# A change to a kernel

A Trainium2 kernel in Tile. Each change is traced through the code before it is run; then its result is given, and at the end why.

## The inputs

From the reference program:

~~~python
D_MODEL = 2048
BATCH = 1
SEQ = 256
DEPTH = 2
N_A_LAYERS = DEPTH // 2
N_B_LAYERS = DEPTH - N_A_LAYERS
CHUNK = 128
A_EXPAND = 2
A_WIDTH = A_EXPAND * D_MODEL
A_GROUPS = 8
A_GROUP_DIM = A_WIDTH // A_GROUPS
B_HEADS = 16
B_HEAD_DIM = D_MODEL // B_HEADS
B_WIDTH = B_HEADS * B_HEAD_DIM
Q_BLOCK = 128
DN_ALPHA = (2.0 * DEPTH) ** 0.25
DN_BETA = (8.0 * DEPTH) ** -0.25
LN_EPS = 1e-5
kernel_name = "yoco_gmlp_stickbreaking_deepnorm"
_drawn_inputs = setup_inputs
def setup_inputs(seed: int = 0) -> dict:
    key = jax.random.key(seed)
    ks = jax.random.split(key, 16)
    f32 = jnp.float32
    x = jax.random.normal(ks[0], (BATCH, SEQ, D_MODEL), f32)
    a_w_in = jax.random.normal(ks[1], (N_A_LAYERS, D_MODEL, 3 * A_WIDTH), f32) * D_MODEL ** -0.5
    a_b_in = 0.02 * jax.random.normal(ks[2], (N_A_LAYERS, 3 * A_WIDTH), f32)
    a_vln_g = 1.0 + 0.02 * jax.random.normal(ks[3], (N_A_LAYERS, A_WIDTH), f32)
    a_vln_b = 0.02 * jax.random.normal(ks[4], (N_A_LAYERS, A_WIDTH), f32)
    a_w_s = jax.random.normal(ks[5], (N_A_LAYERS, A_GROUPS, CHUNK, CHUNK), f32) * CHUNK ** -0.5
    a_b_s = 1.0 + 0.02 * jax.random.normal(ks[6], (N_A_LAYERS, A_GROUPS, CHUNK), f32)
    a_w_out = jax.random.normal(ks[7], (N_A_LAYERS, A_WIDTH, D_MODEL), f32) * (A_WIDTH ** -0.5 * DN_BETA)
    kv_w = jax.random.normal(ks[8], (D_MODEL, 2 * B_WIDTH), f32) * D_MODEL ** -0.5
    b_w_in = jax.random.normal(ks[9], (N_B_LAYERS, D_MODEL, 2 * B_WIDTH), f32) * D_MODEL ** -0.5
    b_w_out = jax.random.normal(ks[10], (N_B_LAYERS, B_WIDTH, D_MODEL), f32) * (B_WIDTH ** -0.5 * DN_BETA)
    ln_g = 1.0 + 0.02 * jax.random.normal(ks[11], (DEPTH, D_MODEL), f32)
    ln_b = 0.02 * jax.random.normal(ks[12], (DEPTH, D_MODEL), f32)
    return {"x": x, "a_w_in": a_w_in, "a_b_in": a_b_in, "a_vln_g": a_vln_g, "a_vln_b": a_vln_b,
            "a_w_s": a_w_s, "a_b_s": a_b_s, "a_w_out": a_w_out, "kv_w": kv_w,
            "b_w_in": b_w_in, "b_w_out": b_w_out, "ln_g": ln_g, "ln_b": ln_b}
def setup_inputs(seed=0):
    import zlib
    import numpy as np
    out = dict(_drawn_inputs(seed))
    spreads = {}
    factors = {'a_b_in': 8.0, 'a_vln_g': 8.0, 'a_vln_b': 8.0, 'a_b_s': 8.0}
    for name, (base, spread) in spreads.items():
        noise = np.random.default_rng([zlib.crc32(name.encode()), seed]).standard_normal(out[name].shape)
        drawn = base * np.exp(spread * noise) if base else spread * noise
        out[name] = __import__('jax').numpy.asarray(drawn.astype(out[name].dtype))
    for name, factor in factors.items():
        out[name] = (out[name] * factor).astype(out[name].dtype)
    return out
~~~

## The kernel

This version passes the check below.

~~~python
from contextlib import ExitStack
import concourse.bass as bass
import concourse.tile as tile
from concourse import mybir
from concourse.masks import make_identity
from concourse._compat import with_exitstack
F32 = mybir.dt.float32
F32R = mybir.dt.float32r
AF = mybir.ActivationFunctionType
ALU = mybir.AluOpType
PSUM = bass.MemoryType.PSUM
P = 128
D = 2048
S = 256
NTOK = S // P
AW = 4096
G = 8
NT = 512
KD = D // P
KA = AW // P
HEADS = 16
HPT = NT // P
ALPHA = 4.0 ** 0.25
EPS = 1e-5
SCALE = float(P) ** -0.5
CK = 2
WB = 5
TAIL = 7
WARM = 8
@with_exitstack
def trunk_kernel(ctx, tc, x, xT, w_in, b_in, vln_g, vln_b, w_sT, b_sT, w_out, kv_w, bw_in, bw_out, ln_g, ln_b, out):
    nc = tc.nc
    const = ctx.enter_context(tc.tile_pool(name="const", bufs=1))
    wraw = ctx.enter_context(tc.tile_pool(name="wraw", bufs=5))
    wspl = ctx.enter_context(tc.tile_pool(name="wspl", bufs=WB))
    big = ctx.enter_context(tc.tile_pool(name="big", bufs=20))
    bcp = ctx.enter_context(tc.tile_pool(name="bcp", bufs=3))
    small = ctx.enter_context(tc.tile_pool(name="small", bufs=4))
    ps_acc = ctx.enter_context(tc.tile_pool(name="ps_acc", bufs=4, space=PSUM))
    ps_aux = ctx.enter_context(tc.tile_pool(name="ps_aux", bufs=4, space=PSUM))
    uid = [0]
    def nm(s):
        uid[0] += 1
        return f"{s}_{uid[0]}"
    def big_tile(shape, dt, s):
        return big.tile(shape, dt, tag="big", name=nm(s))
    def aux(s):
        return ps_aux.tile([P, NT], F32, tag="aux", name=nm(s))
    def bcast(row, q=nc.gpsimd):
        t = bcp.tile([P, NT], F32, tag="bc", name=nm("bc"))
        q.dma_start(t, row.partition_broadcast(P))
        return t
    def split(hi, lo, src):
        nc.scalar.copy(hi, src)
        nc.vector.tensor_tensor(out=lo, in0=src, in1=hi.bitcast(F32), op=ALU.subtract)
    def mm3(acc, ah, al, bh, bl, start, stop, **kw):
        nc.tensor.matmul(acc, lhsT=ah, rhs=bh, start=start, stop=False, **kw)
        nc.tensor.matmul(acc, lhsT=ah, rhs=bl, start=False, stop=False, **kw)
        nc.tensor.matmul(acc, lhsT=al, rhs=bh, start=False, stop=stop, **kw)
    ident = const.tile([P, P], F32, name="ident")
    make_identity(nc, ident)
    zrow = big_tile([P, NT], F32, "zrow")
    nc.vector.memset(zrow, 0.0)
    eps_t = const.tile([P, 1], F32, name="eps_t")
    nc.vector.memset(eps_t, EPS)
    lut = small.tile([P, 1], F32, tag="lut", name="lut", bufs=1)
    nc.scalar.activation(lut, eps_t, AF.Gelu_apprx_tanh)
    wz = big_tile([P, NT], F32R, "wz")
    nc.vector.tensor_copy(wz, zrow)
    warm = aux("warm")
    for i in range(WARM):
        nc.tensor.matmul(warm, lhsT=wz[:, 0:P], rhs=wz, start=(i == 0), stop=(i == WARM - 1))
    xTh = const.tile([P, KD, S], F32R, name="xTh")
    xTl = const.tile([P, KD, S], F32R, name="xTl")
    def load_chunk(wv, c, col0, spill=False, ahead=None):
        r = wraw.tile([P, CK, NT], F32, tag="raw", name=nm("raw"))
        src = wv[:, c * CK : (c + 1) * CK, col0 : col0 + NT]
        if not ahead:
            nc.sync.dma_start(r, src)
        if spill:
            wh, wl = big_tile([P, CK, NT], F32R, "wh"), big_tile([P, CK, NT], F32R, "wl")
        else:
            wh = wspl.tile([P, CK, NT], F32R, tag="wh", name=nm("wh"))
            wl = wspl.tile([P, CK, NT], F32R, tag="wl", name=nm("wl"))
        if ahead:
            for j in range(CK):
                ahead(j - CK)
                nc.sync.dma_start(r[:, j, :], src[:, j, :])
                split(wh[:, j, :], wl[:, j, :], r[:, j, :])
        else:
            split(wh, wl, r)
        return wh, wl
    def gemm(w, col0, nk, stat, evac, tail=0, head=0, ahead=None, halves=False):
        accs = [ps_acc.tile([P, NT], F32, tag="acc", name=nm("acc")) for _ in range(NTOK)]
        wv = w.rearrange("(k p) n -> p k n", p=P)
        nch = nk // CK
        wh, wl = [None] * nch, [None] * nch
        def load(c):
            halve = halves and c == 0
            if ahead and not halve:
                ahead(c)
            wh[c], wl[c] = load_chunk(wv, c, col0, spill=nch - tail <= c < nch - WB, ahead=ahead if halve else None)
        def use(c, toks):
            for j in range(CK):
                k = c * CK + j
                sh, sl = stat(k)
                for tok in toks:
                    ts = slice(tok * P, (tok + 1) * P)
                    mm3(accs[tok], sh[:, ts], sl[:, ts], wh[c][:, j, :], wl[c][:, j, :],
                        start=(k == 0), stop=(k == nk - 1))
        both = list(range(NTOK))
        for c in range(head):
            load(c)
            use(c, [0])
        for c in range(head):
            use(c, [1])
        for c in range(head, nch - tail):
            load(c)
            use(c, both)
        for c in range(nch - tail, nch):
            load(c)
            use(c, [0])
        if tail:
            evac(0, accs[0])
            for c in range(nch - tail, nch):
                use(c, [1])
            evac(1, accs[1])
        else:
            for tok in both:
                evac(tok, accs[tok])
    def rsqrt_var(mv, s):
        ve = small.tile([P, 1], F32, tag="ve", name=nm("ve"))
        nc.vector.tensor_scalar(out=ve, in0=mv[:, 1:2], scalar1=EPS, scalar2=None, op0=ALU.add)
        sd = small.tile([P, 1], F32, tag="sd", name=nm("sd"))
        nc.scalar.activation(sd, ve, AF.Sqrt)
        y0 = small.tile([P, 1], F32, tag="y0", name=nm("y0"))
        nc.vector.reciprocal(y0, sd)
        t = small.tile([P, 1], F32, tag="nt", name=nm("nt"))
        nc.vector.tensor_scalar(out=t, in0=y0, scalar1=y0, scalar2=ve, op0=ALU.mult, op1=ALU.mult)
        t2 = small.tile([P, 1], F32, tag="nt2", name=nm("nt2"))
        nc.vector.tensor_scalar(out=t2, in0=t, scalar1=-0.5, scalar2=1.5, op0=ALU.mult, op1=ALU.add)
        y1 = small.tile([P, 1], F32, tag="y1", name=nm(s))
        nc.vector.tensor_tensor(out=y1, in0=y0, in1=t2, op=ALU.mult)
        return y1
    def aggregate(stats, s):
        mv = small.tile([P, 2], F32, tag="mv", name=nm("mv"))
        nc.vector.bn_aggr(mv, stats)
        return mv, rsqrt_var(mv, s)
    def ln_apply(dst, src, mv, rstd, g, b):
        nc.vector.scalar_tensor_tensor(out=dst, in0=src, scalar=mv[:, 0:1], in1=g, op0=ALU.subtract, op1=ALU.mult)
        nc.vector.scalar_tensor_tensor(out=dst, in0=dst, scalar=rstd, in1=b, op0=ALU.mult, op1=ALU.add)
    xTv = xT.rearrange("(k p) t -> p k t", p=P)
    def load_xT(a, b, q):
        xr = big_tile([P, b - a, S], F32, "xTr")
        q.dma_start(xr, xTv[:, a:b, :])
        for i in range(a, b, 2):
            e = min(i + 2, b)
            split(xTh[:, i:e, :], xTl[:, i:e, :], xr[:, i - a : e - a, :])
    def xstat(k):
        return xTh[:, k, :], xTl[:, k, :]
    def x_ahead(c):
        if c < 0:
            load_xT(c + CK, c + CK + 1, nc.scalar)
        else:
            load_xT(c * CK, (c + 1) * CK, nc.sync)
    vt = []
    vstats = const.tile([P, NTOK, G, 6], F32, name="vstats")
    for n in range(G):
        v = big_tile([P, NTOK, NT], F32, "v")
        vt.append(v)
        bias = []
        def ahead(c, n=n, bias=bias):
            if n == 0:
                x_ahead(c)
            if c == 5:
                bias.append(bcast(b_in[AW + n * NT : AW + (n + 1) * NT], nc.sync))
        def evac_v(tok, acc, v=v, bias=bias, n=n):
            nc.vector.tensor_tensor(out=v[:, tok, :], in0=acc, in1=bias[0], op=ALU.add)
            nc.scalar.activation(v[:, tok, :], v[:, tok, :], AF.Gelu_apprx_tanh)
            nc.vector.bn_stats(vstats[:, tok, n, :], v[:, tok, :])
        gemm(w_in, AW + n * NT, KD, xstat, evac_v, ahead=ahead, halves=n == 0)
    wsh = big_tile([P, G, P], F32R, "wsh")
    wsl = big_tile([P, G, P], F32R, "wsl")
    wsr = big_tile([P, G, P], F32, "wsr")
    nc.sync.dma_start(wsr, w_sT.rearrange("g s t -> s g t"))
    nc.gpsimd.affine_select(out=wsr, in_=wsr, pattern=[[0, G], [1, P]], base=0, channel_multiplier=-1,
                            compare_op=ALU.is_ge, fill=0.0)
    split(wsh, wsl, wsr)
    bs = const.tile([P, G], F32, name="bs")
    nc.sync.dma_start(bs, b_sT)
    vmv, vrs = [], []
    for tok in range(NTOK):
        m, r = aggregate(vstats[:, tok, :, :], f"vrs{tok}")
        m2 = const.tile([P, 2], F32, name=f"vmv{tok}")
        r2 = const.tile([P, 1], F32, name=f"vrstd{tok}")
        nc.vector.tensor_copy(m2, m)
        nc.vector.tensor_copy(r2, r)
        vmv.append(m2)
        vrs.append(r2)
    zTh, zTl = [], []
    for n in range(G):
        gam = bcast(vln_g[n * NT : (n + 1) * NT])
        bet = bcast(vln_b[n * NT : (n + 1) * NT])
        v = vt[n]
        vh = big_tile([P, NTOK, NT], F32R, "vh")
        vl = big_tile([P, NTOK, NT], F32R, "vl")
        for tok in range(NTOK):
            ln_apply(v[:, tok, :], v[:, tok, :], vmv[tok], vrs[tok], gam, bet)
            split(vh[:, tok, :], vl[:, tok, :], v[:, tok, :])
        u = big_tile([P, NTOK, NT], F32, "u")
        ubias = bcast(b_in[n * NT : (n + 1) * NT])
        def evac_u(tok, acc, u=u, bias=ubias, vh=vh, vl=vl, n=n):
            nc.vector.tensor_tensor(out=u[:, tok, :], in0=acc, in1=bias, op=ALU.add)
            nc.scalar.activation(u[:, tok, :], u[:, tok, :], AF.Gelu_apprx_tanh)
            mp = aux("mix")
            mm3(mp, wsh[:, n, :], wsl[:, n, :], vh[:, tok, :], vl[:, tok, :], True, True)
            nc.vector.scalar_tensor_tensor(out=u[:, tok, :], in0=mp, scalar=bs[:, n : n + 1], in1=u[:, tok, :],
                                           op0=ALU.add, op1=ALU.mult)
        gemm(w_in, n * NT, KD, xstat, evac_u)
        gt = big_tile([P, NTOK, NT], F32, "g")
        gbias = bcast(b_in[2 * AW + n * NT : 2 * AW + (n + 1) * NT])
        def evac_g(tok, acc, gt=gt, bias=gbias, u=u):
            nc.vector.tensor_tensor(out=gt[:, tok, :], in0=acc, in1=bias, op=ALU.add)
            nc.scalar.activation(gt[:, tok, :], gt[:, tok, :], AF.Silu)
            nc.vector.tensor_tensor(out=gt[:, tok, :], in0=gt[:, tok, :], in1=u[:, tok, :], op=ALU.mult)
        gemm(w_in, 2 * AW + n * NT, KD, xstat, evac_g)
        zh = big_tile([P, HPT, S], F32R, "zh")
        zl = big_tile([P, HPT, S], F32R, "zl")
        zTh.append(zh)
        zTl.append(zl)
        for half in range(2):
            tp = aux("ztp")
            for kk in range(2):
                for tok in range(NTOK):
                    c = (2 * half + kk) * P
                    nc.tensor.transpose(out=tp[:, (kk * NTOK + tok) * P : (kk * NTOK + tok + 1) * P],
                                        in_=gt[:, tok, c : c + P], identity=ident)
            hs = slice(2 * half, 2 * half + 2)
            split(zh[:, hs, :], zl[:, hs, :], tp.rearrange("p (k t) -> p k t", k=2))
    def residual_gemm(w, nk, stat, rt, layer, finish):
        stats = [small.tile([P, 4, 6], F32, tag=f"st{tok}", name=nm("st"), bufs=1) for tok in range(NTOK)]
        gb = []
        for n in range(4):
            last = n == 3
            def evac(tok, acc, n=n, last=last):
                r = rt[n][:, tok, :]
                with tc.high_priority():
                    nc.vector.scalar_tensor_tensor(out=r, in0=r, scalar=ALPHA, in1=acc, op0=ALU.mult, op1=ALU.add)
                    nc.vector.bn_stats(stats[tok][:, n, :], r)
                    if last:
                        mv, rstd = aggregate(stats[tok], "lrs")
                        finish(tok, mv, rstd, gb)
            if last:
                for m in range(4):
                    cs = slice(m * NT, (m + 1) * NT)
                    lt = big_tile([P, 2, NT], F32, "lgb")
                    g, b = lt[:, 0, :], lt[:, 1, :]
                    nc.gpsimd.dma_start(g, ln_g[layer, cs].partition_broadcast(P))
                    nc.gpsimd.dma_start(b, ln_b[layer, cs].partition_broadcast(P))
                    gb.append((g, b))
            gemm(w, n * NT, nk, stat, evac, tail=TAIL if last else 0)
    xv = x.rearrange("(c p) n -> p c n", p=P)
    rt = []
    for n in range(4):
        r = big_tile([P, NTOK, NT], F32, "r")
        nc.gpsimd.dma_start(r, xv[:, :, n * NT : (n + 1) * NT])
        rt.append(r)
    def finish1(tok, mv, rstd, gb):
        for m in range(4):
            g, b = gb[m]
            r = rt[m][:, tok, :]
            ln_apply(r, r, mv, rstd, g, b)
            tp = aux("xtp")
            for kk in range(4):
                nc.tensor.transpose(out=tp[:, kk * P : (kk + 1) * P], in_=r[:, kk * P : (kk + 1) * P], identity=ident)
            ks, ts = slice(4 * m, 4 * m + 4), slice(tok * P, (tok + 1) * P)
            split(xTh[:, ks, ts], xTl[:, ks, ts], tp.rearrange("p (k t) -> p k t", k=4))
    def zstat(k):
        return zTh[k // HPT][:, k % HPT, :], zTl[k // HPT][:, k % HPT, :]
    residual_gemm(w_out, KA, zstat, rt, 0, finish1)
    ntri = const.tile([P, P], F32R, name="ntri")
    nones = const.tile([P, P], F32R, name="nones")
    tri_f = small.tile([P, P], F32, tag="trif", name="tri_f", bufs=1)
    nc.vector.memset(tri_f, -1.0)
    nc.vector.tensor_copy(nones, tri_f)
    nc.gpsimd.affine_select(out=tri_f, in_=tri_f, pattern=[[-1, P]], base=0, channel_multiplier=1,
                            compare_op=ALU.is_ge, fill=0.0)
    nc.vector.tensor_copy(ntri, tri_f)
    att = ctx.enter_context(tc.tile_pool(name="att", bufs=1))
    SC = S + P
    zero = att.tile([P, P], F32, name="zero")
    nc.vector.memset(zero, 0.0)
    def padded(s):
        t = att.tile([P, NT], F32R, name=s)
        nc.vector.tensor_copy(t[:, 0:P], zero)
        return t
    sps = [(padded(f"sph{i}"), padded(f"spl{i}")) for i in range(2)]
    wts = [(padded(f"wth{i}"), padded(f"wtl{i}")) for i in range(HPT)]
    def scratch(s):
        return bcp.tile([P, NT], F32, tag="bc", name=nm(s))
    def diag(t):
        d = t[:, 0:S].rearrange("p (c w) -> p c w", w=P)
        nc.gpsimd.affine_select(out=d, in_=d, pattern=[[0, 2], [1, P]], base=-1, channel_multiplier=-1,
                                compare_op=ALU.is_ge, fill=0.0)
    kw = dict(skip_group_check=True)
    def gemm_T(w, col0, evac):
        accs = [ps_acc.tile([P, NT], F32, tag="acc", name=nm("acc")) for _ in range(2)]
        wv = w.rearrange("(k p) n -> p k n", p=P)
        for c in range(KD // CK):
            wh, wl = load_chunk(wv, c, col0)
            for i in range(HPT):
                o = accs[i // 2][:, (i % 2) * S : (i % 2 + 1) * S]
                for j in range(CK):
                    k = c * CK + j
                    cs = slice(i * P, (i + 1) * P)
                    mm3(o, wh[:, j, cs], wl[:, j, cs], xTh[:, k, :], xTl[:, k, :],
                        start=(k == 0 and i % 2 == 0), stop=(k == KD - 1), **kw)
        for i in range(2):
            evac(slice(2 * i, 2 * i + 2), accs[i].rearrange("p (h t) -> p h t", h=2))
    def scores(h, qT, kT):
        (qh, ql), (kh, kl) = qT, kT
        zp = aux("zp")
        mm3(zp[:, 0:S], kh[:, h, P:S], kl[:, h, P:S], qh[:, h, :], ql[:, h, :], True, False, **kw)
        mm3(zp[:, S : 2 * S], kh[:, h, 0:P], kl[:, h, 0:P], qh[:, h, :], ql[:, h, :], False, False, **kw)
        z = zp[:, P:NT]
        sp = scratch("sp")[:, 0:SC]
        nc.scalar.activation(sp, z, AF.Abs)
        nc.scalar.activation(sp, sp, AF.Exp, scale=-1.0)
        nc.scalar.activation(sp, sp, AF.Ln, bias=1.0)
        nc.vector.scalar_tensor_tensor(out=sp, in0=z, scalar=0.0, in1=sp, op0=ALU.max, op1=ALU.add)
        diag(sp)
        sph, spl = sps[h % 2]
        split(sph[:, P:NT], spl[:, P:NT], sp)
        for s_ in (sph, spl):
            nc.tensor.matmul(z, lhsT=ntri, rhs=s_[:, P:NT], start=False, stop=False, **kw)
        for s_ in (sph, spl):
            nc.tensor.matmul(zp[:, S : 2 * S], lhsT=nones, rhs=s_[:, 0:S], start=False, stop=s_ is spl, **kw)
        w = scratch("w")[:, 0:SC]
        nc.scalar.activation(w, z, AF.Exp)
        diag(w)
        wh, wl = wts[h]
        split(wh[:, P:NT], wl[:, P:NT], w)
    def weighted(i, v, sg, z2h, z2l):
        vh, vl = v
        op = aux("op")
        for hh in range(2):
            h = 2 * i + hh
            wh, wl = wts[h]
            hs = slice(h * P, (h + 1) * P)
            o = op[:, hh * S : (hh + 1) * S]
            mm3(o, vh[:, 0, hs], vl[:, 0, hs], wh[:, S:NT], wl[:, S:NT], hh == 0, False, **kw)
            mm3(o, vh[:, 1, hs], vl[:, 1, hs], wh[:, 0:S], wl[:, 0:S], False, hh == 1, **kw)
        z2 = scratch("z2").rearrange("p (h t) -> p h t", h=2)
        i2 = slice(2 * i, 2 * i + 2)
        nc.vector.tensor_tensor(out=z2, in0=op.rearrange("p (h t) -> p h t", h=2), in1=sg[:, i2, :], op=ALU.mult)
        split(z2h[:, i2, :], z2l[:, i2, :], z2)
    z2s = []
    for j in range(4):
        v = big_tile([P, NTOK, NT], F32R, "avh"), big_tile([P, NTOK, NT], F32R, "avl")
        gemm(kv_w, D + j * NT, KD, xstat, lambda tok, acc, v=v: split(v[0][:, tok, :], v[1][:, tok, :], acc),
             head=WB if j == 0 else 0)
        kT = big_tile([P, HPT, S], F32R, "kTh"), big_tile([P, HPT, S], F32R, "kTl")
        gemm_T(kv_w, j * NT, lambda i, acc, kT=kT: split(kT[0][:, i, :], kT[1][:, i, :], acc))
        qT = big_tile([P, HPT, S], F32R, "qTh"), big_tile([P, HPT, S], F32R, "qTl")
        def evac_q(i, acc, qT=qT):
            h, l = qT[0][:, i, :], qT[1][:, i, :]
            nc.scalar.mul(h, acc, SCALE)
            nc.vector.scalar_tensor_tensor(out=l, in0=acc, scalar=SCALE, in1=h.bitcast(F32), op0=ALU.mult, op1=ALU.subtract)
        gemm_T(bw_in, j * NT, evac_q)
        for h in range(HPT):
            scores(h, qT, kT)
        sg = big_tile([P, HPT, S], F32, "sg")
        gemm_T(bw_in, D + j * NT, lambda i, acc, sg=sg: nc.scalar.activation(sg[:, i, :], acc, AF.Silu))
        z2h, z2l = big_tile([P, HPT, S], F32R, "z2h"), big_tile([P, HPT, S], F32R, "z2l")
        z2s.append((z2h, z2l))
        for i in range(HPT // 2):
            weighted(i, v, sg, z2h, z2l)
    def z2stat(k):
        h, l = z2s[k // HPT]
        return h[:, k % HPT, :], l[:, k % HPT, :]
    ov = out.rearrange("(c p) n -> p c n", p=P)
    def finish2(tok, mv, rstd, gb):
        for m in range(4):
            g, b = gb[m]
            r = rt[m][:, tok, :]
            ln_apply(r, r, mv, rstd, g, b)
            nc.sync.dma_start(ov[:, tok, m * NT : (m + 1) * NT], r)
    residual_gemm(bw_out, KD, z2stat, rt, 1, finish2)
_INS = ["x", "xT", "w_in", "b_in", "vln_g", "vln_b", "w_sT", "b_sT", "w_out", "kv_w", "bw_in", "bw_out", "ln_g", "ln_b"]
def kernel(x, a_w_in, a_b_in, a_vln_g, a_vln_b, a_w_s, a_b_s, a_w_out, kv_w, b_w_in, b_w_out, ln_g, ln_b):
    import numpy as np
    import concourse.bacc as bacc
    from concourse.bass_utils import run_bass_kernel_spmd
    c = np.ascontiguousarray
    x = np.asarray(x)
    arrays = {
        "x": c(x[0]),
        "xT": c(x[0].T),
        "w_in": c(a_w_in[0]),
        "b_in": c(a_b_in[0]),
        "vln_g": c(a_vln_g[0]),
        "vln_b": c(a_vln_b[0]),
        "w_sT": c(np.asarray(a_w_s)[0].transpose(0, 2, 1)),
        "b_sT": c(np.asarray(a_b_s)[0].T),
        "w_out": c(a_w_out[0]),
        "kv_w": c(kv_w),
        "bw_in": c(b_w_in[0]),
        "bw_out": c(b_w_out[0]),
        "ln_g": c(ln_g),
        "ln_b": c(ln_b),
    }
    nc = bacc.Bacc("TRN2", target_bir_lowering=False, num_devices=1)
    args = [nc.dram_tensor(f"in_{n}", arrays[n].shape, mybir.dt.from_np(arrays[n].dtype), kind="ExternalInput").ap()
            for n in _INS]
    args.append(nc.dram_tensor("out_0", (S, D), F32, kind="ExternalOutput").ap())
    with tile.TileContext(nc, schedule_with_timeline_sim=True) as tc:
        trunk_kernel(tc, *args)
    r = run_bass_kernel_spmd(nc, [{f"in_{n}": arrays[n] for n in _INS}], core_ids=[0])
    return r.results[0]["out_0"].reshape(1, S, D)
~~~

## The check

Each version is built for the chip and then run in the instruction-level simulator with its race detector on. The run must end, and the outputs must be finite and agree with the reference within bounds. A version can fail by a data race, a semaphore race, a deadlock, NaN or inf, wrong values, a read of memory that it has not written, or a refusal by the build. The simulator fills memory that was never written with NaN and refuses most reads of bytes that still belong to an earlier tile. Tile gives a tile its slot at its first write; tiles of one tag take their slots in the order in which the code first writes them, while other ready work may be reordered; a deadlock over slots is found when the kernel is built.

## Change 1, to the kernel above

~~~diff
--- before.py
+++ after.py
@@ -25,15 +25,19 @@
 SCALE = float(P) ** -0.5
 CK = 2
 WB = 5
+HPINS = {6: (0, 1)}
 TAIL = 7
-WARM = 8
+HEAD = 7
+ACT_M = (1, 3)
+PINS = {4: (0, 1), 5: (2, 3)}
+WARM = 7
 @with_exitstack
-def trunk_kernel(ctx, tc, x, xT, w_in, b_in, vln_g, vln_b, w_sT, b_sT, w_out, kv_w, bw_in, bw_out, ln_g, ln_b, out):
+def trunk_kernel(ctx, tc, x, xT, w_in, b_in, vln_g, vln_b, w_sT, b_sT, w_out, kv_w, bw_in, bw_out, ln_g, ln_b, ln_gT, ln_bT, out):
     nc = tc.nc
     const = ctx.enter_context(tc.tile_pool(name="const", bufs=1))
     wraw = ctx.enter_context(tc.tile_pool(name="wraw", bufs=5))
     wspl = ctx.enter_context(tc.tile_pool(name="wspl", bufs=WB))
-    big = ctx.enter_context(tc.tile_pool(name="big", bufs=20))
+    big = ctx.enter_context(tc.tile_pool(name="big", bufs=26))
     bcp = ctx.enter_context(tc.tile_pool(name="bcp", bufs=3))
     small = ctx.enter_context(tc.tile_pool(name="small", bufs=4))
     ps_acc = ctx.enter_context(tc.tile_pool(name="ps_acc", bufs=4, space=PSUM))
@@ -54,9 +58,10 @@
         nc.scalar.copy(hi, src)
         nc.vector.tensor_tensor(out=lo, in0=src, in1=hi.bitcast(F32), op=ALU.subtract)
     def mm3(acc, ah, al, bh, bl, start, stop, **kw):
-        nc.tensor.matmul(acc, lhsT=ah, rhs=bh, start=start, stop=False, **kw)
+        first = nc.tensor.matmul(acc, lhsT=ah, rhs=bh, start=start, stop=False, **kw)
         nc.tensor.matmul(acc, lhsT=ah, rhs=bl, start=False, stop=False, **kw)
         nc.tensor.matmul(acc, lhsT=al, rhs=bh, start=False, stop=stop, **kw)
+        return first
     ident = const.tile([P, P], F32, name="ident")
     make_identity(nc, ident)
     zrow = big_tile([P, NT], F32, "zrow")
@@ -90,7 +95,7 @@
         else:
             split(wh, wl, r)
         return wh, wl
-    def gemm(w, col0, nk, stat, evac, tail=0, head=0, ahead=None, halves=False):
+    def gemm(w, col0, nk, stat, evac, tail=0, head=0, ahead=None, halves=False, cuts=1, after=None):
         accs = [ps_acc.tile([P, NT], F32, tag="acc", name=nm("acc")) for _ in range(NTOK)]
         wv = w.rearrange("(k p) n -> p k n", p=P)
         nch = nk // CK
@@ -99,19 +104,33 @@
             halve = halves and c == 0
             if ahead and not halve:
                 ahead(c)
-            wh[c], wl[c] = load_chunk(wv, c, col0, spill=nch - tail <= c < nch - WB, ahead=ahead if halve else None)
-        def use(c, toks):
+            wh[c], wl[c] = load_chunk(wv, c, col0, spill=nch - tail <= c < nch - WB or c < head - WB, ahead=ahead if halve else None)
+        full = [(slice(0, NT), accs[0])], [(slice(0, NT), accs[1])]
+        if cuts > 1:
+            w_ = NT // cuts
+            full = full[0], [(slice(i * w_, (i + 1) * w_), (aux("acc") if i else accs[1])[:, 0:w_]) for i in range(cuts)]
+        def use(c, toks, pieces=full):
+            first = None
             for j in range(CK):
                 k = c * CK + j
                 sh, sl = stat(k)
                 for tok in toks:
                     ts = slice(tok * P, (tok + 1) * P)
-                    mm3(accs[tok], sh[:, ts], sl[:, ts], wh[c][:, j, :], wl[c][:, j, :],
-                        start=(k == 0), stop=(k == nk - 1))
+                    for cs, acc in pieces[tok]:
+                        m = mm3(acc, sh[:, ts], sl[:, ts], wh[c][:, j, cs], wl[c][:, j, cs],
+                                start=(k == 0), stop=(k == nk - 1))
+                        first = first or m
+            return first
         both = list(range(NTOK))
         for c in range(head):
-            load(c)
-            use(c, [0])
+            if c < head - WB:
+                load(c)
+            else:
+                with tc.issue_after(after[0][0] if c < 6 else after[1][0]):
+                    load(c)
+            first = use(c, [0])
+            for m in HPINS.get(c, ()):
+                order(after[1][1][m], first)
         for c in range(head):
             use(c, [1])
         for c in range(head, nch - tail):
@@ -121,31 +140,41 @@
             load(c)
             use(c, [0])
         if tail:
-            evac(0, accs[0])
-            for c in range(nch - tail, nch):
-                use(c, [1])
-            evac(1, accs[1])
+            pins = evac(0, accs[0]) or {}
+            for cs, acc in full[1]:
+                for c in range(nch - tail, nch):
+                    first = use(c, [1], (None, [(cs, acc)]))
+                    for t in pins.get(c - (nch - tail), ()):
+                        order(t, first)
+                evac(1, acc, cs)
         else:
             for tok in both:
                 evac(tok, accs[tok])
-    def rsqrt_var(mv, s):
+    def order(*ins):
+        for a, b in zip(ins, ins[1:]):
+            tc.add_manual_dep(b.ins, a.ins.name,
+                              mybir.DependencyInfo(mybir.DependencyClass.NoSync, mybir.DependencyReason.DATA),
+                              reason="issue order")
+    def rsqrt_var(mv, s, fill=None):
         ve = small.tile([P, 1], F32, tag="ve", name=nm("ve"))
         nc.vector.tensor_scalar(out=ve, in0=mv[:, 1:2], scalar1=EPS, scalar2=None, op0=ALU.add)
         sd = small.tile([P, 1], F32, tag="sd", name=nm("sd"))
         nc.scalar.activation(sd, ve, AF.Sqrt)
         y0 = small.tile([P, 1], F32, tag="y0", name=nm("y0"))
-        nc.vector.reciprocal(y0, sd)
+        filler = fill() if fill else None
+        chain = [nc.vector.reciprocal(y0, sd)]
         t = small.tile([P, 1], F32, tag="nt", name=nm("nt"))
-        nc.vector.tensor_scalar(out=t, in0=y0, scalar1=y0, scalar2=ve, op0=ALU.mult, op1=ALU.mult)
+        chain.append(nc.vector.tensor_scalar(out=t, in0=y0, scalar1=y0, scalar2=ve, op0=ALU.mult, op1=ALU.mult))
         t2 = small.tile([P, 1], F32, tag="nt2", name=nm("nt2"))
-        nc.vector.tensor_scalar(out=t2, in0=t, scalar1=-0.5, scalar2=1.5, op0=ALU.mult, op1=ALU.add)
+        chain.append(nc.vector.tensor_scalar(out=t2, in0=t, scalar1=-0.5, scalar2=1.5, op0=ALU.mult, op1=ALU.add))
         y1 = small.tile([P, 1], F32, tag="y1", name=nm(s))
-        nc.vector.tensor_tensor(out=y1, in0=y0, in1=t2, op=ALU.mult)
-        return y1
-    def aggregate(stats, s):
+        chain.append(nc.vector.tensor_tensor(out=y1, in0=y0, in1=t2, op=ALU.mult))
+        order(*([filler] if filler else []), *chain)
+        return y1, chain[-1]
+    def aggregate(stats, s, fill=None):
         mv = small.tile([P, 2], F32, tag="mv", name=nm("mv"))
         nc.vector.bn_aggr(mv, stats)
-        return mv, rsqrt_var(mv, s)
+        return mv, *rsqrt_var(mv, s, fill and (lambda: fill(mv)))
     def ln_apply(dst, src, mv, rstd, g, b):
         nc.vector.scalar_tensor_tensor(out=dst, in0=src, scalar=mv[:, 0:1], in1=g, op0=ALU.subtract, op1=ALU.mult)
         nc.vector.scalar_tensor_tensor(out=dst, in0=dst, scalar=rstd, in1=b, op0=ALU.mult, op1=ALU.add)
@@ -190,7 +219,7 @@
     nc.sync.dma_start(bs, b_sT)
     vmv, vrs = [], []
     for tok in range(NTOK):
-        m, r = aggregate(vstats[:, tok, :, :], f"vrs{tok}")
+        m, r, _ = aggregate(vstats[:, tok, :, :], f"vrs{tok}")
         m2 = const.tile([P, 2], F32, name=f"vmv{tok}")
         r2 = const.tile([P, 1], F32, name=f"vrstd{tok}")
         nc.vector.tensor_copy(m2, m)
@@ -237,19 +266,24 @@
                                         in_=gt[:, tok, c : c + P], identity=ident)
             hs = slice(2 * half, 2 * half + 2)
             split(zh[:, hs, :], zl[:, hs, :], tp.rearrange("p (k t) -> p k t", k=2))
-    def residual_gemm(w, nk, stat, rt, layer, finish):
-        stats = [small.tile([P, 4, 6], F32, tag=f"st{tok}", name=nm("st"), bufs=1) for tok in range(NTOK)]
+    def residual_gemm(w, nk, stat, rt, layer, finish, fill=None, cuts=1):
+        groups = 3 + cuts
+        stats = [small.tile([P, groups, 6], F32, tag=f"st{tok}{cuts}", name=nm("st"), bufs=1) for tok in range(NTOK)]
         gb = []
         for n in range(4):
             last = n == 3
-            def evac(tok, acc, n=n, last=last):
-                r = rt[n][:, tok, :]
+            def evac(tok, acc, cs=slice(0, NT), n=n, last=last):
+                r = rt[n][:, tok, cs]
                 with tc.high_priority():
                     nc.vector.scalar_tensor_tensor(out=r, in0=r, scalar=ALPHA, in1=acc, op0=ALU.mult, op1=ALU.add)
-                    nc.vector.bn_stats(stats[tok][:, n, :], r)
-                    if last:
-                        mv, rstd = aggregate(stats[tok], "lrs")
-                        finish(tok, mv, rstd, gb)
+                    if last and cuts > 1 and tok == 0:
+                        for i in range(cuts):
+                            nc.vector.bn_stats(stats[tok][:, n + i, :], rt[n][:, tok, i * NT // cuts : (i + 1) * NT // cuts])
+                    else:
+                        nc.vector.bn_stats(stats[tok][:, n + cs.start * cuts // NT, :], r)
+                    if last and cs.stop == NT:
+                        mv, rstd, ins = aggregate(stats[tok], "lrs", fill and (lambda mv: fill(tok, mv, gb)))
+                        return finish(tok, mv, rstd, gb, ins)
             if last:
                 for m in range(4):
                     cs = slice(m * NT, (m + 1) * NT)
@@ -258,26 +292,52 @@
                     nc.gpsimd.dma_start(g, ln_g[layer, cs].partition_broadcast(P))
                     nc.gpsimd.dma_start(b, ln_b[layer, cs].partition_broadcast(P))
                     gb.append((g, b))
-            gemm(w, n * NT, nk, stat, evac, tail=TAIL if last else 0)
+            gemm(w, n * NT, nk, stat, evac, tail=TAIL if last else 0, cuts=cuts)
+        return gb
     xv = x.rearrange("(c p) n -> p c n", p=P)
     rt = []
     for n in range(4):
         r = big_tile([P, NTOK, NT], F32, "r")
         nc.gpsimd.dma_start(r, xv[:, :, n * NT : (n + 1) * NT])
         rt.append(r)
-    def finish1(tok, mv, rstd, gb):
+    gT = const.tile([P, KD], F32, name="gT")
+    bT = const.tile([P, KD], F32, name="bT")
+    nc.gpsimd.dma_start(gT, ln_gT)
+    nc.gpsimd.dma_start(bT, ln_bT)
+    anchor = []
+    def fill1(tok, mv, gb):
+        r = rt[0][:, tok, :]
+        return nc.vector.scalar_tensor_tensor(out=r, in0=r, scalar=mv[:, 0:1], in1=gb[0][0], op0=ALU.subtract, op1=ALU.mult)
+    def finish1(tok, mv, rstd, gb, ins):
+        last = []
+        anchor.append((ins.ins, last))
         for m in range(4):
+            r = rt[m][:, tok, :]
             g, b = gb[m]
-            r = rt[m][:, tok, :]
-            ln_apply(r, r, mv, rstd, g, b)
+            with tc.issue_after(ins.ins):
+                if m in ACT_M:
+                    nc.vector.tensor_scalar(out=r, in0=r, scalar1=mv[:, 0:1], scalar2=rstd, op0=ALU.subtract, op1=ALU.mult)
+                else:
+                    if m:
+                        nc.vector.scalar_tensor_tensor(out=r, in0=r, scalar=mv[:, 0:1], in1=g, op0=ALU.subtract, op1=ALU.mult)
+                    nc.vector.scalar_tensor_tensor(out=r, in0=r, scalar=rstd, in1=b, op0=ALU.mult, op1=ALU.add)
             tp = aux("xtp")
             for kk in range(4):
-                nc.tensor.transpose(out=tp[:, kk * P : (kk + 1) * P], in_=r[:, kk * P : (kk + 1) * P], identity=ident)
+                c = slice(kk * P, (kk + 1) * P)
+                t = nc.tensor.transpose(out=tp[:, c], in_=r[:, c], identity=ident)
+            last.append(t)
+            if m in ACT_M:
+                xf = bcp.tile([P, NT], F32, tag="bc", name=nm("xf"))
+                for kk in range(4):
+                    c, k = slice(kk * P, (kk + 1) * P), 4 * m + kk
+                    nc.scalar.activation(xf[:, c], tp[:, c], AF.Identity, scale=gT[:, k : k + 1], bias=bT[:, k : k + 1])
+                tp = xf
             ks, ts = slice(4 * m, 4 * m + 4), slice(tok * P, (tok + 1) * P)
             split(xTh[:, ks, ts], xTl[:, ks, ts], tp.rearrange("p (k t) -> p k t", k=4))
+        return {c: [last[m] for m in ms] for c, ms in PINS.items()}
     def zstat(k):
         return zTh[k // HPT][:, k % HPT, :], zTl[k // HPT][:, k % HPT, :]
-    residual_gemm(w_out, KA, zstat, rt, 0, finish1)
+    gb0 = residual_gemm(w_out, KA, zstat, rt, 0, finish1, fill=fill1)
     ntri = const.tile([P, P], F32R, name="ntri")
     nones = const.tile([P, P], F32R, name="nones")
     tri_f = small.tile([P, P], F32, tag="trif", name="tri_f", bufs=1)
@@ -288,14 +348,13 @@
     nc.vector.tensor_copy(ntri, tri_f)
     att = ctx.enter_context(tc.tile_pool(name="att", bufs=1))
     SC = S + P
-    zero = att.tile([P, P], F32, name="zero")
+    zero = att.tile([P, 2, P], F32, name="zero")
     nc.vector.memset(zero, 0.0)
     def padded(s):
-        t = att.tile([P, NT], F32R, name=s)
-        nc.vector.tensor_copy(t[:, 0:P], zero)
-        return t
-    sps = [(padded(f"sph{i}"), padded(f"spl{i}")) for i in range(2)]
-    wts = [(padded(f"wth{i}"), padded(f"wtl{i}")) for i in range(HPT)]
+        t = big_tile([P, 2, NT], F32R, s)
+        nc.vector.tensor_copy(t[:, :, 0:P], zero)
+        return t[:, 0, :], t[:, 1, :]
+    sps, wts = [], []
     def scratch(s):
         return bcp.tile([P, NT], F32, tag="bc", name=nm(s))
     def diag(t):
@@ -358,7 +417,10 @@
     for j in range(4):
         v = big_tile([P, NTOK, NT], F32R, "avh"), big_tile([P, NTOK, NT], F32R, "avl")
         gemm(kv_w, D + j * NT, KD, xstat, lambda tok, acc, v=v: split(v[0][:, tok, :], v[1][:, tok, :], acc),
-             head=WB if j == 0 else 0)
+             head=HEAD if j == 0 else 0, after=anchor)
+        if j == 0:
+            sps += [padded("sp_hl") for _ in range(2)]
+            wts += [padded("wt_hl") for _ in range(HPT)]
         kT = big_tile([P, HPT, S], F32R, "kTh"), big_tile([P, HPT, S], F32R, "kTl")
         gemm_T(kv_w, j * NT, lambda i, acc, kT=kT: split(kT[0][:, i, :], kT[1][:, i, :], acc))
         qT = big_tile([P, HPT, S], F32R, "qTh"), big_tile([P, HPT, S], F32R, "qTl")
@@ -367,6 +429,11 @@
             nc.scalar.mul(h, acc, SCALE)
             nc.vector.scalar_tensor_tensor(out=l, in0=acc, scalar=SCALE, in1=h.bitcast(F32), op0=ALU.mult, op1=ALU.subtract)
         gemm_T(bw_in, j * NT, evac_q)
+        if j == 0:
+            for m in ACT_M:
+                (g, b), r = gb0[m], rt[m]
+                for t, op in ((g, ALU.mult), (b, ALU.add)):
+                    nc.vector.tensor_tensor(out=r, in0=r, in1=t.unsqueeze(1).to_broadcast([P, NTOK, NT]), op=op)
         for h in range(HPT):
             scores(h, qT, kT)
         sg = big_tile([P, HPT, S], F32, "sg")
@@ -379,14 +446,20 @@
         h, l = z2s[k // HPT]
         return h[:, k % HPT, :], l[:, k % HPT, :]
     ov = out.rearrange("(c p) n -> p c n", p=P)
-    def finish2(tok, mv, rstd, gb):
-        for m in range(4):
-            g, b = gb[m]
-            r = rt[m][:, tok, :]
-            ln_apply(r, r, mv, rstd, g, b)
-            nc.sync.dma_start(ov[:, tok, m * NT : (m + 1) * NT], r)
-    residual_gemm(bw_out, KD, z2stat, rt, 1, finish2)
-_INS = ["x", "xT", "w_in", "b_in", "vln_g", "vln_b", "w_sT", "b_sT", "w_out", "kv_w", "bw_in", "bw_out", "ln_g", "ln_b"]
+    def fill2(tok, mv, gb):
+        r = rt[0][:, tok, :]
+        return nc.vector.scalar_tensor_tensor(out=r, in0=r, scalar=mv[:, 0:1], in1=gb[0][0], op0=ALU.subtract, op1=ALU.mult)
+    def finish2(tok, mv, rstd, gb, ins):
+        with tc.issue_after(ins.ins):
+            for m in range(4):
+                g, b = gb[m]
+                r = rt[m][:, tok, :]
+                if m:
+                    nc.vector.scalar_tensor_tensor(out=r, in0=r, scalar=mv[:, 0:1], in1=g, op0=ALU.subtract, op1=ALU.mult)
+                nc.vector.scalar_tensor_tensor(out=r, in0=r, scalar=rstd, in1=b, op0=ALU.mult, op1=ALU.add)
+                nc.sync.dma_start(ov[:, tok, m * NT : (m + 1) * NT], r)
+    residual_gemm(bw_out, KD, z2stat, rt, 1, finish2, fill=fill2, cuts=2)
+_INS = ["x", "xT", "w_in", "b_in", "vln_g", "vln_b", "w_sT", "b_sT", "w_out", "kv_w", "bw_in", "bw_out", "ln_g", "ln_b", "ln_gT", "ln_bT"]
 def kernel(x, a_w_in, a_b_in, a_vln_g, a_vln_b, a_w_s, a_b_s, a_w_out, kv_w, b_w_in, b_w_out, ln_g, ln_b):
     import numpy as np
     import concourse.bacc as bacc
@@ -408,6 +481,8 @@
         "bw_out": c(b_w_out[0]),
         "ln_g": c(ln_g),
         "ln_b": c(ln_b),
+        "ln_gT": c(np.asarray(ln_g)[0].reshape(KD, P).T),
+        "ln_bT": c(np.asarray(ln_b)[0].reshape(KD, P).T),
     }
     nc = bacc.Bacc("TRN2", target_bir_lowering=False, num_devices=1)
     args = [nc.dram_tensor(f"in_{n}", arrays[n].shape, mybir.dt.from_np(arrays[n].dtype), kind="ExternalInput").ap()
~~~

### Trace

1. Hunks in order.
- Constants: `HPINS`, `HEAD = 7`, `ACT_M`, `PINS`, `WARM = 7`; two new inputs; `big` goes from 20 to 26 slots.
- `mm3` returns its first matmul.
- `gemm`: new `cuts` and `after`; spill also for `c < head - WB`; token 1 may be cut into column pieces, the later ones in tag `aux`; head loads under `issue_after`; pins on first matmuls.
- `order` is new; `rsqrt_var` and `aggregate` take a filler and return the last instruction too.
- `residual_gemm`: stats have `3 + cuts` groups, `evac` has `cs`, `cuts` is handed to `gemm`, and `gb` is returned.
- `fill1`/`finish1`: for m = 1, 3, gain and bias are applied after the transpose on ScalarE through `gT`, `bT` and a `bc` tile.
- `zero` is widened; the padded buffers move from `att` to six `big` tiles.
- The j == 0 patch of `rt[1]`, `rt[3]`; `fill2`/`finish2`, with `cuts=2` in the last residual; host arrays for `ln_gT`, `ln_bT`.

2. Is there SBUF space? Bytes per partition, small tiles rounded to 32.
- const: 512 + 32 + 32768 + 384 + 32 + 128 + 128 (`gT`, `bT`) + 1024 = 35008.
- wraw 20480, wspl 40960, big 26 x 4096 = 106496, bcp 6144.
- small: 28 x 32 = 896, lut 32, stats 96 + 96 + 128 + 128 = 448, trif 512, total 1888.
- att 1024.
- The sum is 212000. The Trainium skill's SBUF page gives 224 KiB less 16 KiB, which is 212992. It fits, with less than 1,000 to spare.

3. Do the `big` slots deadlock at the first boundary? In the last `w_out` gemm nch = 16 and tail = 7, so chunks 9 and 10 spill into 4 tiles. z tiles 0..3 (8 slots) are finished by c = 7. Live in the tail: 8 z, 4 r, 4 lgb, 4 spill = 20. The head spills c = 0, 1 (`c < head - WB` = 2), 4 more, giving 24 of 26. Head chunks 2..6 take exactly 5 wspl slots, freed by tail chunks 11..15. No slot waits on a later instruction.

4. And in the attention loop? At j = 3: r 4, padded 6, av 2, kT 2, qT 2, sg 1, z2 8 = 25. At j = 0 two lgb tiles stay for the patch, and z2 is 2, giving 21. The last residual needs 4 r + 8 z2 + 4 lgb + 4 spill = 20 once the padded tiles have had their last reads. That count holds too.

5. Can the order edges form a cycle? `order(t, first)` makes a tail matmul follow token 0's transposes; those depend on `evac(0, accs[0])`, traced before, and on nothing in token 1's tail. Their four `aux` tiles are drained by split or activation, which do not need the tail matmuls. `HPINS` c = 6 follows token 1's transposes m = 0, 1, all traced before the kv gemm. `issue_after(after[0][0])` and `after[1][0]` name the two `y1` instructions, also earlier; chunks 2..6 occupy five raw slots while held. Every edge points backwards, so there is no cycle.

6. Is the norm arithmetic preserved? For m = 0 the filler does `(r - mean) * g` and the later op does `* rstd + b`. For m = 2 both ops are kept. For m = 1, 3, `(r - mean) * rstd` is transposed, then Identity with `scale=gT[:, k : k + 1]`, `bias=bT[...]`. `gT` is `ln_g[0].reshape(KD, P).T`, so partition p, column k holds feature 128k + p, matching k = 4m + kk. ScalarE may read PSUM, and the scale and bias are per-partition pointers in SBUF. `xf` columns 0..511 are written by four activations before `split` reads them. `gT` and `bT` are filled by DMA. The residual copy gets gain and bias at j == 0, before the second residual. `gb0` is the returned `gb`, four entries, indices 1 and 3 valid.

7. Padded buffers: `t[:, :, 0:P]` takes 128 zeros in both halves; `split` fills P:NT before each full-range read. `s_[:, 0:S]` reads zeros plus the first written block. `sps` and `wts` are filled before `scores`. All of it is written before it is read.

8. Statistics with `cuts = 2`: groups = 5. n = 0..2 write index n. At n = 3 token 0 writes 3 and 4; token 1 writes 3 + 0 and 3 + 256·2//512 = 4. All five are written before `bn_aggr`. The stats tags differ from the first residual's (`st01` against `st02`).

9. Which gemms are cut? The call reads `gemm(w, n * NT, nk, stat, evac, tail=TAIL if last else 0, cuts=cuts)`. Only the tail depends on `last`; `cuts` = 2 reaches n = 0, 1, 2 as well. Run n = 0 of `bw_out`: nch = 8, tail = 0, head = 0. `if cuts > 1` replaces `full[1]` by `[(0:256, accs[1][:, 0:256]), (256:512, aux[:, 0:256])]`. The loop over c = 0..7 calls `use(c, both)` with `pieces=full`. First trip, c = 0, tok = 1: the first mm3 writes accs[1] columns 0..255, the second writes the aux tile columns 0..255. The middle trip c = 4 and the last c = 7 address the same pieces. Nothing ever writes `accs[1]` columns 256..511.

10. Who reads them? tail is 0, so the branch taken is `for tok in both: evac(tok, accs[tok])`. For tok = 1, `cs` defaults to `slice(0, NT)` and the op is `scalar_tensor_tensor(out=r, in0=r, scalar=ALPHA, in1=acc, ...)` with acc the full [128, 512] tile. It reads 1024 bytes per partition that this tile has not written. The aux piece holding the right sums is never read for n = 0..2.

11. What do those bytes hold? `ps_acc` has four slots, each used in full by many earlier accumulators (`gemm_T` fills both 256-column halves). They therefore belong to an earlier tile, and the simulator refuses such a read. `start=True` on a 256-column output clears has_written bits over the bank, and by the PSUM page of the Trainium skill it does not clear or write data, so the matmul gives the upper half no content.

12. The n = 3 gemm is consistent: `for cs, acc in full[1]` evacuates each piece with its own `cs`. The first residual has cuts = 1, where `full[1]` is the whole bank. The fault is confined to `bw_out` n = 0, 1, 2, token 1.

13. Weighing: space, slots, order edges and the moved affine all close, so the build should complete. The broadcast call `unsqueeze(1).to_broadcast` is left as a small doubt about the builder. The read of `accs[1]` columns 256..511 at `bw_out` n = 0 happens on every schedule, ahead of any comparison of outputs. Forecast: refusal of a read of another tile's bytes; wrong values would be only what follows if it were let through.

Verdict before the run: it reads memory that it has not written, or goes out of bounds (chance of passing: 3 in 100).

### Result

The version read memory that it had not written, or went out of bounds.

~~~text
RuntimeError: Attempt to read data for psum tensor acc_1543_9660 (id: 155) accessed memory that's potentially conflicting with
  - acc_1470_9035 (line 366, id: 145)
~~~

## Trying a fix

Steps 9 to 11 found this fault: `acc_1543_9660` is likely `accs[1]` of `bw_out` n = 0, whose upper 256 columns still belong to `acc_1470_9035`, likely an earlier accumulator of `ps_acc`. The cut must reach only the gemm whose evacuation takes pieces, n = 3, as `tail` already does.

~~~diff
--- before.py
+++ after.py
@@ -293,5 +293,5 @@
                     nc.gpsimd.dma_start(b, ln_b[layer, cs].partition_broadcast(P))
                     gb.append((g, b))
-            gemm(w, n * NT, nk, stat, evac, tail=TAIL if last else 0, cuts=cuts)
+            gemm(w, n * NT, nk, stat, evac, tail=TAIL if last else 0, cuts=cuts if last else 1)
         return gb
     xv = x.rearrange("(c p) n -> p c n", p=P)
~~~

With `cuts` = 1 for n = 0, 1, 2, both pieces are whole banks, so `evac` reads only columns that matmuls wrote. At n = 3 each piece is evacuated by its own `cs`, and all five statistics groups are written. No tile is added. The risk left is a fault hidden behind this one, such as the spare of less than 1,000 bytes, already granted by the completed build, or an order among engines at the tail. Chance of passing: 88 in 100.

The patched version passed the check.

The run confirms that limiting the cut to n = 3 is enough for the check; the patched version was not run on a chip. The patch cures the fault: the matmuls and `evac` of n = 0, 1, 2 again cover the same 512 columns. It adds no order edge and gives up only a cut that was never evacuated in pieces. The cut tail, both fillers and the pins remain. The printed code shows no second place to mend, and no run tested another hunk alone.

## Why change 1 failed

The deciding rule is that most reads of bytes still belonging to an earlier tile are refused, as this one was; it comes from the check's text and the message. Before the change `gemm` had one full-width accumulator per token, so the matmuls wrote all that `evac(tok, accs[tok])` read. A chip would be harmed (not run): by the code the upper half is stale and the aux sums are dropped. The Trainium skill's PSUM page says that `first_mm` clears bits, not data.

The trace in hindsight. The forecast of the trace was right, by the right cause. Steps 9 and 10 decided it, and step 11 correctly expected an earlier tile's bytes. Counting `nm` calls places the pair: from the second accumulator of `gemm_T(bw_in, j * NT, evac_q)` at j = 3 to `accs[1]` of the n = 0 gemm is 73 names, and 1543 - 1470 = 73. It is also four `acc` allocations earlier, in a pool of four. The space total of 212000 bytes, the counts of 20, 24, 25 and 21 `big` slots and the five statistics groups recount. The first result shows that the build finished. The patched version leaves `to_broadcast`, the order edges and the `big` slots unchanged, and its pass settles those doubts for this check.

To carry over. When a change splits an accumulator into column pieces behind a parameter, check for each caller and each branch that the evacuation walks the same pieces as the matmuls, above all where another argument such as `tail` picks the branch.
